# A change to a kernel

A Trainium2 kernel in raw Bass. Each change is traced through the code before it is run; then its result is given, and at the end why.

## The inputs

From the reference program:

~~~python
D_MODEL = 1024
BATCH = 1
SEQ = 1024
DEPTH = 1
CHUNK = 64
Q_BLOCK = 128
MEM_LEN = 256
POOL_WIDTH = D_MODEL
POOL_WINDOWS = (2, 4, 8, 16)
POOL_GROUPS = len(POOL_WINDOWS)
POOL_GROUP_DIM = POOL_WIDTH // POOL_GROUPS
DIFF_HEADS = 8
DIFF_HEAD_DIM = 64
DIFF_WIDTH = DIFF_HEADS * 2 * DIFF_HEAD_DIM
LAMBDA_INIT_BASE = 0.8
LAMBDA_INIT_AMP = 0.6
LAMBDA_INIT_RATE = 0.3
REL_BUCKETS = 32
REL_MAX_DIST = 128
CROSS_HEADS = 4
CROSS_HEAD_DIM = D_MODEL // CROSS_HEADS
D_FF = 4 * D_MODEL
IN_WIDTH = POOL_WIDTH + 3 * DIFF_WIDTH
EPS = 1e-6
NEG_INF = -1e30
kernel_name = "hybrid_pool_diffattn_gated_encoder"
_drawn_inputs = setup_inputs
def setup_inputs(seed: int = 0) -> dict:
    key = jax.random.key(seed)
    ks = jax.random.split(key, 32)
    f32 = jnp.float32
    def nrm(k, shape, fan_in):
        return jax.random.normal(k, shape, f32) * (fan_in ** -0.5)
    def gain(k, shape):
        return 1.0 + 0.05 * jax.random.normal(k, shape, f32)
    L = DEPTH
    return {
        "x": jax.random.normal(ks[0], (BATCH, SEQ, D_MODEL), f32),
        "mem": jax.random.normal(ks[1], (BATCH, MEM_LEN, D_MODEL), f32),
        "norm_mix_g": gain(ks[2], (L, D_MODEL)),
        "w_in": nrm(ks[3], (L, D_MODEL, IN_WIDTH), D_MODEL),
        "w_pool_group": nrm(ks[4], (L, POOL_GROUPS, POOL_GROUP_DIM, POOL_GROUP_DIM), POOL_GROUP_DIM),
        "pool_scale": gain(ks[5], (L, POOL_WIDTH)),
        "w_a_proj": nrm(ks[6], (L, POOL_WIDTH, D_MODEL), POOL_WIDTH),
        "lambda_q1": 0.1 * jax.random.normal(ks[7], (L, DIFF_HEAD_DIM), f32),
        "lambda_k1": 0.1 * jax.random.normal(ks[8], (L, DIFF_HEAD_DIM), f32),
        "lambda_q2": 0.1 * jax.random.normal(ks[9], (L, DIFF_HEAD_DIM), f32),
        "lambda_k2": 0.1 * jax.random.normal(ks[10], (L, DIFF_HEAD_DIM), f32),
        "subln_g": gain(ks[11], (L, 2 * DIFF_HEAD_DIM)),
        "rel_bias": 0.1 * jax.random.normal(ks[12], (REL_BUCKETS, DIFF_HEADS), f32),
        "w_b_proj": nrm(ks[13], (L, DIFF_WIDTH, D_MODEL), DIFF_WIDTH),
        "w_gate": nrm(ks[14], (L, D_MODEL, 2 * D_MODEL), D_MODEL),
        "b_gate": 0.01 * jax.random.normal(ks[15], (L, 2 * D_MODEL), f32),
        "w_out": nrm(ks[16], (L, D_MODEL, D_MODEL), D_MODEL),
        "norm_cross_g": gain(ks[17], (L, D_MODEL)),
        "norm_mem_g": gain(ks[18], (L, D_MODEL)),
        "w_cq": nrm(ks[19], (L, D_MODEL, D_MODEL), D_MODEL),
        "w_ckv": nrm(ks[20], (L, D_MODEL, 2 * D_MODEL), D_MODEL),
        "w_co": nrm(ks[21], (L, D_MODEL, D_MODEL), D_MODEL),
        "norm_mlp_g": gain(ks[22], (L, D_MODEL)),
        "w_ff1": nrm(ks[23], (L, D_MODEL, D_FF), D_MODEL),
        "w_ff2": nrm(ks[24], (L, D_FF, D_MODEL), D_FF),
        "final_norm_g": gain(ks[25], (D_MODEL,)),
    }
def setup_inputs(seed=0):
    import zlib
    import numpy as np
    out = dict(_drawn_inputs(seed))
    spreads = {}
    factors = {'lambda_k1': 200.0,
     'lambda_q2': 8.0,
     'lambda_k2': 8.0,
     'subln_g': 2.698,
     'b_gate': 8.0,
     'norm_cross_g': 8.0,
     'norm_mem_g': 8.0,
     'lambda_q1': 64.0,
     'norm_mlp_g': 6.488}
    for name, (base, spread) in spreads.items():
        noise = np.random.default_rng([zlib.crc32(name.encode()), seed]).standard_normal(out[name].shape)
        drawn = base * np.exp(spread * noise) if base else spread * noise
        out[name] = __import__('jax').numpy.asarray(drawn.astype(out[name].dtype))
    for name, factor in factors.items():
        out[name] = (out[name] * factor).astype(out[name].dtype)
    return out
~~~

## The kernel

This version passes the check below. Parts that the changes do not touch are left out, as marked.

~~~python
from contextlib import ExitStack
import concourse.bass as bass
from concourse import mybir
F32 = mybir.dt.float32
F32R = mybir.dt.float32r
ALU = mybir.AluOpType
ACT = mybir.ActivationFunctionType
AX = mybir.AxisListType
P = 128
S = 1024
D = 1024
KT = D // P
ST = S // P
HALF = 512
HEADS = 8
DH = 64
# ... lines 17 to 22 stand in the diff
LAMBDA_INIT = 0.8 - 0.6
NEG = -1e30
BW = S + P
BL = BW + P
ZP = 16
J_QKV = 0
J_MIXB = J_QKV + 3 * HEADS
J_U = J_MIXB + 2 * KT
J_GRP = J_U + KT
# ... lines 32 to 43 left out
H_CQ = H_OUT + 2 * KT
H_CKV = H_CQ + 2 * KT
H_CA = H_CKV + 2 * KT
# ... lines 47 to 49 left out
def build(nc, x, mem, norm_mix_g, w_in, w_pool_group, pool_scale, w_a_proj,
# ... lines 51 to 54 left out
    with ctx:
        origin = (nc.sbuf_base + 63) // 64 * 64
        sizes = {}
        def at(name, shape, dt, offset):
            n = 4
            for s in shape[1:]:
                n *= s
            sizes[name] = (offset, offset + n)
            return nc.alloc_sbuf_tensor_at(name, shape, dt, offset=origin + offset)
        K = 1024
        RX, RY, RR, RW, RL = 0, 64 * K, 128 * K, 160 * K, 184 * K
        XH = at("x_hi", [P, KT, S], F32R, RX)
        XL = at("x_lo", [P, KT, S], F32R, RX + 32 * K)
        YH = at("y_hi", [P, KT, S], F32R, RY)
# ... lines 69 to 75 left out
        WL = at("w_lo", [P, 2, KT, P], F32R, RW + 16 * K)
        o = RL
        def small(name, shape, dt=F32):
            nonlocal o
            t = at(name, shape, dt, o)
            o = (sizes[name][1] + 31) // 32 * 32
            return t
        RB = small("rstd_rows", [P, S])
        IDN = small("ident", [P, P])
        ONES = small("ones", [P, 8])
        GV = small("gains", [P, 5, KT])
        PSC = small("pool_scales", [P, KT])
        BG = small("gate_bias", [P, 2 * KT])
        GSUB = small("subln", [P, 2])
        SS = small("sum_squares", [P, 8])
        VAR = small("variance", [P, 8])
        SQR = small("root", [P, 8])
        R8 = small("rstd", [P, 8])
        LAM = small("lambda_parts", [P, 8])
# ... lines 95 to 112 stand in the diff
        BST = at("bias_rows", [P, 2, BL], F32, RY + 6 * K)
        XSQ = at("x_squared", [P, D], F32, RY + 20 * K)
        TBL = at("bias_table", [32, HEADS], F32, RY + 5 * K)
        LV = at("lambda_vectors", [P, 4, DH], F32, RY + 24 * K)
        GT = at("gate_in", [P, 2, HALF], F32, LFREE)
        GS = at("gate", [P, 2, HALF], F32, LFREE + 4 * K)
# ... lines 119 to 122 left out
        PL = at("pooled", [P, S], F32, LFREE + 12 * K + 192)
# ... lines 124 to 127 left out
        CQ32 = at("cq_full", [P, 2, HALF], F32, LFREE)
        MN = at("mem_natural", [P, 2, D], F32, LFREE + 8 * K)
        MSQ = at("mem_squared", [P, D], F32, LFREE + 4 * K)
        MTH = at("mem_t_hi", [P, KT, MEM], F32R, RY)
        MTL = at("mem_t_lo", [P, KT, MEM], F32R, RY + 8 * K)
        CKH = at("ck_hi", [P, KT, MEM], F32R, RY + 16 * K)
# ... lines 134 to 145 stand in the diff
        OUTT = at("out_natural", [P, 2, D], F32, RY + 32 * K)
        top = max(v[1] for v in sizes.values())
        assert origin + top <= nc.sbuf_top, (origin, top, nc.sbuf_top)
        bias_scratch = nc.dram_tensor("bias_scratch", (HEADS, P * (BL + 1)), F32, kind="Internal").ap()
        def bank(name, n=1):
            return ctx.enter_context(nc.psum_tensor(name, [P, n * 512], F32))
        G = [bank("half0"), bank("half1")]
        SC = bank("score_banks", 2)
        TP = bank("transpose_banks", 2)
        OP = bank("out_bank")
        NB = bank("stats_bank")
        XB = [TP[:, 0:HALF], TP[:, HALF:S], G[0][:, :], G[1][:, :]]
        MB = [TP[:, 0:HALF], TP[:, HALF:S], SC[:, 0:HALF], SC[:, HALF:S]]
        def sem(name):
            return ctx.enter_context(nc.semaphore(name))
        w_loaded = [sem("w_loaded_even"), sem("w_loaded_odd")]
        w_hi_split = sem("w_hi_split")
        w_split = sem("w_split")
        half_done = sem("half_done")
        half_read = sem("half_read")
# ... lines 166 to 177 left out
        rows_read = sem("rows_read")
# ... lines 179 to 184 left out
        lam_exp = sem("lam_exp")
        lam_step = sem("lam_step")
# ... lines 187 to 192 stand in the diff
        recip_done = sem("recip_done")
        p1_scaled = sem("p1_scaled")
        probs_ready = sem("probs_ready")
        probs_t_ready = sem("probs_t_ready")
        probs_t_hi = sem("probs_t_hi")
        probs_t_read = sem("probs_t_read")
        vt_ready = sem("vt_ready")
# ... lines 200 to 203 left out
        out_squared = sem("out_squared")
# ... lines 205 to 229 left out
        mem_scaled = sem("mem_scaled")
        mt_ready = sem("mt_ready")
# ... lines 232 to 238 stand in the diff
        cs_ready = sem("cs_ready")
        cs_max = sem("cs_max")
        cs_neg = sem("cs_neg")
        cs_exp = sem("cs_exp")
        cs_recip = sem("cs_recip")
        cp_ready = sem("cp_ready")
        cpt_ready = sem("cpt_ready")
# ... lines 246 to 252 stand in the diff
        e_sq = sem("e_sq")
        e_acc = sem("e_acc")
# ... lines 255 to 259 left out
        N_CONST = 16
        def cols(w, c0):
# ... lines 262 to 267 stand in the diff
            sp.dma_start(OH[:], bucket_onehot).then_inc(const_loaded, 16)
            sp.dma_start(TBL[:], rel_bias).then_inc(const_loaded, 16)
            sp.dma_start(IDN[:], identity).then_inc(const_loaded, 16)
# ... lines 271 to 371 left out
        def _(pool):
            nc.gpsimd.memset(BT[:], 8 * NEG).then_inc(mask_set, 1)
            def split(slot, t, loaded, freed):
                pool.wait_ge(w_loaded[slot], loaded)
                if freed is not None:
                    pool.wait_ge(half_done, freed)
                own_wait(nc.gpsimd.tensor_scalar(WH[:, slot], WR[:, slot], 1.0, 1.0, ALU.mult,
                                                 ALU.mult), mask_set, 1).then_inc(w_hi_split, 1)
# ... lines 380 to 388 stand in the diff
                split(j, J_GRP + j, 16 * (J_GRP // 2) + 64, H_GRP - 2 + 2 * j)
            extra = 48
            def splits(t0, t1, h0, per_job, first2):
                for j in range(2):
                    split(j, t0 + j, 16 * (t0 // 2) + 16 + extra, first2[j])
# ... lines 394 to 401 left out
        def _(pe):
            mm = nc.tensor.matmul
            def job_half(slot, hf, ah, al, ks=range(KT), ready=None, fresh=True):
                r = slice(hf * HALF, (hf + 1) * HALF)
                acc = G[hf][:, :]
                for k in ks:
# ... lines 408 to 411 left out
                    ins = mm(acc, WL[:, slot, k, :], ah[:, k, r], start=False, stop=(k == KT - 1))
# ... lines 413 to 459 left out
            def stats(sq, t0=0, n=ST):
                for t in range(n):
                    ins = mm(NB[:, t0 + t:t0 + t + 1], sq[:, t * P:(t + 1) * P], ONES[:, 0:1], start=True,
                             stop=True)
                ins.then_inc(stats_ready, 1)
# ... lines 465 to 479 left out
            def v_transposes(h):
                pe.wait_ge(half_read, 6 * h + 6)
                pe.wait_ge(probs_t_read, 8 * h)
                for t in range(ST):
                    ins = nc.tensor.transpose(TP[:, t * P:(t + 1) * P], VT[:, t * P:(t + 1) * P], IDN[:])
                ins.then_inc(vt_ready, 1)
            def scores(h, q, m):
# ... lines 487 to 493 stand in the diff
                    w = min(HALF, kl - c)
                    mm(SC[:, c:c + w], QA[:, m, q * P:(q + 1) * P], KH[:, m, c:c + w], start=True, stop=False)
                    ins = mm(SC[:, c:c + w], QA[:, m, q * P:(q + 1) * P], KL[:, m, c:c + w],
                             start=False, stop=True)
                ins.then_inc(scores_ready, 1)
            def probs_t(h, q):
                nb = 2 * (q // 2 + 1)
                pe.wait_ge(probs_ready, 8 * h + q + 1)
                pe.wait_ge(probs_t_read, 8 * h + q)
# ... lines 503 to 509 stand in the diff
                pe.wait_ge(probs_t_read, 8 * h + 2 * g + 2)
                pe.wait_ge(out_read, 4 * h + g)
                for t in range(nb):
                    mm(OP[:, 0:2 * P], VH[:, t, :], ATH[:, t, :], start=(t == 0), stop=False)
                    mm(OP[:, 0:2 * P], VH[:, t, :], ATL[:, t, :], start=False, stop=False)
                    ins = mm(OP[:, 0:2 * P], VL[:, t, :], ATH[:, t, :], start=False, stop=(t == nb - 1))
                ins.then_inc(out_ready, 1)
            def piece(par, h, i):
                jn, c = divmod(i, 8)
                slot = (par + jn) % 2
                hf, kk = divmod(c, 4)
                if c in (0, 4):
                    start_half(3 * (h + 1) + jn if c == 0 else None, 6 * (h + 1) + 2 * jn + hf)
                job_half(slot, hf, XH, XL, ks=[2 * kk, 2 * kk + 1])
# ... lines 524 to 545 stand in the diff
                fill[4]()
                pe.wait_ge(out_squared, 4 * h + 4)
                stats(SQO, 4, 4)
# ... lines 549 to 553 left out
                pe.wait_ge(rows_read, 2 * h + 3)
# ... lines 555 to 627 left out
            for k in range(KT):
                if k >= 4:
                    pe.wait_ge(mt_lo, k - 3)
                for t in range(2):
                    ins = nc.tensor.transpose(MB[k % 4][:, t * P:(t + 1) * P], MN[:, t, k * P:(k + 1) * P], IDN[:])
                ins.then_inc(mt_ready, 1)
            def mem_job(slot, t, H, ready=None):
                start_half(t, H)
                for k in range(KT):
                    if ready:
                        ready(k)
                    acc = G[slot][:, 0:MEM]
                    mm(acc, WH[:, slot, k, :], MTH[:, k, :], start=(k == 0), stop=False)
                    mm(acc, WH[:, slot, k, :], MTL[:, k, :], start=False, stop=False)
                    ins = mm(acc, WL[:, slot, k, :], MTH[:, k, :], start=False, stop=(k == KT - 1))
# ... lines 643 to 648 left out
            for k in range(KT):
                if k == 0:
                    pe.wait_ge(half_read, H_CKV + 2 * KT)
                if k % 4 == 0 and k:
                    pe.wait_ge(cv_lo, 2)
                for t in range(2):
                    c = t * HALF + (k % 4) * P
# ... lines 656 to 706 stand in the diff
            with pe.Fori(1, KT // 2) as i:
                for j in range(2):
# ... lines 709 to 738 left out
        def _(act):
# ... lines 740 to 753 left out
            for hf in range(2):
                for k in range(KT):
                    act.wait_ge(xt_ready, n + 1)
                    A(XH[:, k, hf * HALF:(hf + 1) * HALF], XB[n % 4], ACT.Copy,
                      scale=GV[:, 0, k:k + 1]).then_inc(xt_hi, 1)
# ... lines 759 to 765 left out
            def k_splits(h):
                act.wait_ge(half_read, 6 * h + 4)
                for m in range(2):
                    r = slice(m * DH, (m + 1) * DH)
                    rr = slice((1 - m) * DH, (2 - m) * DH)
                    A(KH[r, m, :], K32[r, :], ACT.Copy).then_inc(qk_hi, 1)
                    A(KH[rr, m, :], K32[r, :], ACT.Copy).then_inc(qk_hi, 1)
            act.wait_ge(bias_stored[0], 16 * HEADS // 2)
            act.wait_ge(bias_stored[1], 16 * HEADS // 2)
            act.wait_ge(x_sq, ST)
            q_splits(0)
            k_splits(0)
# ... lines 778 to 784 stand in the diff
                act.wait_ge(probs_t_ready, 8 * h + q + 1)
                if q % 2 == 0:
                    if q:
                        act.wait_ge(out_ready, 4 * h + q // 2)
                    else:
                        act.wait_ge(out_ready, 4 * h)
                j = q % 2
                nc.scalar.copy(ATH[:, 0:nb, j * P:(j + 1) * P],
                               TP[:, 0:nb * P].rearrange("p (t c) -> p t c", c=P)).then_inc(probs_t_hi, 1)
            def out_square(h, g):
# ... lines 795 to 798 left out
                own_wait(A(SQO[:, j * 2 * P:(j + 1) * 2 * P], O32[:, bass.ds(h, 1), g * 2 * P:(g + 1) * 2 * P],
                           ACT.Square), x_sq, ST).then_inc(out_squared, 1)
            def head(h, more):
                act.wait_ge(vt_ready, h + 1)
                act.wait_ge(out_ready, 4 * h)
                nc.scalar.copy(VH[:].rearrange("p t c -> p (t c)"), TP[:, 0:S]).then_inc(v_hi_done, 1)
                for q in range(ST):
                    exps(h, q, 0)
                    if q >= 2:
                        probs_hi(h, q - 2)
# ... lines 809 to 815 stand in the diff
                probs_hi(h, 7)
                if more:
# ... lines 818 to 854 left out
            for n in range(KT):
                for hf in range(2):
                    act.wait_ge(half_read, H_CQ + 2 * n + hf + 1)
                    A(XH[:, n, hf * HALF:(hf + 1) * HALF], CQ32[:, hf, :], ACT.Copy).then_inc(cq_hi, 1)
            for t in range(2):
                act.wait_ge(mem_loaded, 32)
                act.wait_ge(half_read, H_CKV)
                if t:
                    act.wait_ge(mem_sq, t)
                A(MSQ[:], MN[:, t, :], ACT.Square, accum_out=SS[:, t:t + 1]).then_inc(mem_sq, 1)
            root(N_CROSS + 1)
            for k in range(KT):
# ... lines 867 to 905 stand in the diff
            root(N_CROSS + 2)
            def ff_chunk(c):
                for n in range(KT):
                    for hf in range(2):
                        i = c * 16 + (2 * n + hf)
                        act.wait_ge(half_read, c * 32 + (H_MLP + 2 * n + hf + 1))
                        act.wait_ge(f_lo, i - 1 if n else c * 16)
                        A(SF[:, hf, :], TF[:, hf, :], ACT.Square).then_inc(f_sq, 1)
# ... lines 914 to 932 left out
        def _(dve):
# ... lines 934 to 955 left out
            for i in range(2):
                V.tensor_tensor_reduce(out=LV[:, 2 * i, :], in0=LV[:, 2 * i, :], in1=LV[:, 2 * i + 1, :],
                                       scale=1.0, scalar=0.0, op0=ALU.mult, op1=ALU.add,
                                       accum_out=LAM[:, i:i + 1]).then_inc(lam_dot, 1)
# ... lines 960 to 967 left out
            for hf in range(2):
                for k in range(KT):
                    dve.wait_ge(xt_hi, n + 1)
                    r = slice(hf * HALF, (hf + 1) * HALF)
                    V.scalar_tensor_tensor(out=XL[:, k, r], in0=XB[n % 4], scalar=GV[:, 0, k:k + 1],
                                           in1=XH[:, k, r].bitcast(F32), op0=ALU.mult,
                                           op1=ALU.subtract).then_inc(xt_read, 1)
                    n += 1
            rows(1)
            dve.wait_ge(rows_read, 2)
            def take(dst, hf, H):
# ... lines 979 to 990 stand in the diff
                    r = slice(m * DH, (m + 1) * DH)
                    rr = slice((1 - m) * DH, (2 - m) * DH)
                    dve.wait_ge(qk_hi, 6 * h + m + 1)
                    for c in range(2):
                        hs = slice(c * HALF, (c + 1) * HALF)
                        V.tensor_tensor(QA[rr, m, hs], Q32[r, hs], QA[r, m, hs].bitcast(F32),
# ... lines 997 to 1017 stand in the diff
                if q == 0 and m == 0:
# ... lines 1019 to 1026 stand in the diff
            def combine(h, q):
                kl = 2 * P * (q // 2 + 1)
                s = q % 2
                n = 8 * h + q
# ... lines 1031 to 1041 stand in the diff
                j = q % 2
                dve.wait_ge(probs_t_hi, 8 * h + q + 1)
                V.tensor_tensor(ATL[:, 0:nb, j * P:(j + 1) * P],
                                TP[:, 0:nb * P].rearrange("p (t c) -> p t c", c=P),
                                ATH[:, 0:nb, j * P:(j + 1) * P].bitcast(F32),
                                ALU.subtract).then_inc(probs_t_read, 1)
            def take_out(h, g):
                dve.wait_ge(out_ready, 4 * h + g + 1)
                V.tensor_scalar(O32[:, bass.ds(h, 1), g * 2 * P:(g + 1) * 2 * P], OP[:, 0:2 * P], 1.0, None,
                                ALU.mult).then_inc(out_read, 1)
            def head(h, more):
                dve.wait_ge(v_hi_done, h + 1)
                V.tensor_tensor(VL[:].rearrange("p t c -> p (t c)"), TP[:, 0:S],
                                VH[:].rearrange("p t c -> p (t c)").bitcast(F32),
# ... lines 1056 to 1080 stand in the diff
                if more:
                    k_los(h + 1, 1)
                    take_v(h + 1, 0)
# ... lines 1084 to 1200 left out
            for n in range(KT):
                for hf in range(2):
# ... lines 1203 to 1207 left out
                    V.tensor_tensor(XL[:, n, r], CQ32[:, hf, :], XH[:, n, r].bitcast(F32),
                                    ALU.subtract).then_inc(cq_lo, 1)
# ... lines 1210 to 1212 left out
            for t in range(2):
                V.tensor_scalar(MN[:, t, :], MN[:, t, :], R8[:, t:t + 1], None, ALU.mult).then_inc(mem_scaled, 1)
            for k in range(KT):
                dve.wait_ge(mt_hi, k + 1)
                V.scalar_tensor_tensor(out=MTL[:, k, :], in0=MB[k % 4][:, 0:MEM], scalar=GV[:, 2, k:k + 1],
# ... lines 1218 to 1230 stand in the diff
            for r_ in range(2):
                for t in range(2):
                    dve.wait_ge(cv_hi, 2 * r_ + t + 1)
# ... lines 1234 to 1290 stand in the diff
            for n in range(KT):
                for hf in range(2):
                    add_half(n, hf, H_CO + 2 * n + hf)
                    dve.wait_ge(half_read, H_CO + 2 * n + hf + 1)
                    h_parts(2 * KT + 2 * n + hf, n, hf, 3)
            dve.wait_ge(stats_ready, 2 * HEADS + 2)
# ... lines 1297 to 1348 left out
def own_wait(instruction, semaphore, value):
    instruction._wait_ge(semaphore, value)
    return instruction
N_CROSS = 2 + HEADS
def residual_static(act, A, nc, n, H, gain, c0, HT, YH, GV, SQ, half_read, h_hi, h_acc, h_sq):
    for hf in range(2):
# ... lines 1355 to 1384 left out
~~~

## The check

Each version is built for the chip and then run in the instruction-level simulator with its race detector on. The run must end, and the outputs must be finite and agree with the reference within bounds. A version can fail by a data race, a semaphore race, a deadlock, NaN or inf, wrong values, a read of memory that it has not written, or a refusal by the build. The simulator fills memory that was never written with NaN and refuses most reads of bytes that still belong to an earlier tile.

## Change 1, to the kernel above

~~~diff
--- before.py
+++ after.py
@@ -17,6 +17,7 @@
 MEM = 256
 CHEADS = 4
 CDH = D // CHEADS
+CSTEPS = CHEADS * ST // 2
 CHUNKS = 4
 GROUPS = 4
 EPS = 1e-6
@@ -95,18 +96,20 @@
         FIX = small("window_fixes", [P, GROUPS, 16])
         SMX = small("softmax_rows", [P, 3, 2, 2])
         NM, LS, RL2 = SMX[:, 0], SMX[:, 1], SMX[:, 2]
+        CMX = small("cross_maxima", [P, 2, 2])
         LFREE = o
         QA = at("q_stack", [P, 2, S], F32R, RY)
         KH = at("k_hi_twice", [P, 2, S], F32R, RY + 8 * K)
         KL = at("k_lo_twice", [P, 2, S], F32R, RY + 16 * K)
         ATH = at("probs_t_hi", [P, ST, 2 * P], F32R, RY + 24 * K)
         ATL = at("probs_t_lo", [P, ST, 2 * P], F32R, RY + 32 * K)
-        SP_ = at("scores", [P, 2, 2, S], F32, RY + 40 * K)
-        VH = at("v_hi", [P, ST, P], F32R, RY + 56 * K)
-        VL = at("v_lo", [P, ST, P], F32R, RY + 60 * K)
+        PM0 = at("scores_map0", [P, 3, S], F32, RY + 40 * K)
+        PM1 = at("scores_map1", [P, 2, S], F32, RY + 52 * K)
+        VH = at("v_hi", [P, ST, P], F32R, RY + 60 * K)
+        VL = at("v_lo", [P, ST, P], F32R, LFREE + 8 * K)
         Q32 = at("q_full", [P, S], F32, LFREE)
         K32 = at("k_full", [P, S], F32, LFREE + 4 * K)
-        VT = at("v_t", [P, S], F32, LFREE + 8 * K)
+        VT = at("v_t", [P, S], F32, LFREE)
         BT = at("bias_tile", [P, BW], F32, LFREE + 12 * K)
         SQO = at("out_squared", [P, HALF], F32, LFREE + 12 * K + BW * 4)
         OH = at("onehot", [32, BL], F32, RY)
@@ -134,12 +137,10 @@
         CKL = at("ck_lo", [P, KT, MEM], F32R, RY + 24 * K)
         CVH = at("cv_hi", [P, 2, D], F32R, RY + 32 * K)
         CVL = at("cv_lo", [P, 2, D], F32R, RY + 40 * K)
-        CT32 = at("ckv_full", [P, 2, MEM], F32, RY + 48 * K)
         CVT = at("cv_t", [P, KT, MEM], F32, RY + 50 * K)
-        CP = at("cross_probs", [P, 2, MEM], F32, RY + 58 * K)
+        CP = at("cross_probs", [P, 2, 2 * MEM], F32, RY + 58 * K)
         PTH = at("cross_probs_t_hi", [P, 2, S], F32R, LFREE)
         PTL = at("cross_probs_t_lo", [P, 2, S], F32R, LFREE + 8 * K)
-        CO32 = at("cross_out", [P, 2, HALF], F32, RY + 60 * K)
         TF = at("ff_relu", [P, 2, HALF], F32, LFREE)
         SF = at("ff_squared", [P, 2, HALF], F32, LFREE + 4 * K)
         HG = at("h_gained", [P, KT, S], F32, RY)
@@ -187,6 +188,7 @@
         const_set = sem("const_set")
         qk_hi = sem("qk_hi")
         qk_lo = sem("qk_lo")
+        k_lo_copied = sem("k_lo_copied")
         scores_ready = sem("scores_ready")
         scores_read = sem("scores_read")
         exp_done = sem("exp_done")
@@ -232,7 +234,6 @@
         mt_hi = sem("mt_hi")
         mt_lo = sem("mt_lo")
         ck_hi = sem("ck_hi")
-        ck_lo = sem("ck_lo")
         cvt_ready = sem("cvt_ready")
         cv_hi = sem("cv_hi")
         cv_lo = sem("cv_lo")
@@ -246,7 +247,6 @@
         cpt_hi = sem("cpt_hi")
         cpt_lo = sem("cpt_lo")
         co_hi = sem("co_hi")
-        co_lo = sem("co_lo")
         f_sq = sem("f_sq")
         f_hi = sem("f_hi")
         f_lo = sem("f_lo")
@@ -262,6 +262,8 @@
             return w[:, c0:c0 + P].rearrange("(k p) n -> p k n", p=P)
         w_in_, w_gate_, w_out_, w_a_, w_b_ = w_in[0], w_gate[0], w_out[0], w_a_proj[0], w_b_proj[0]
         w_cq_, w_ckv_, w_co_, w1_, w2_ = w_cq[0], w_ckv[0], w_co[0], w_ff1[0], w_ff2[0]
+        def block_scores(q, m):
+            return PM0[:, q % 3, :] if m == 0 else PM1[:, q % 2, :]
         block = ctx.enter_context(nc.Block())
         @block.sync
         def _(sp):
@@ -380,9 +382,29 @@
                 pool.wait_ge(w_hi_split, t + 1)
                 nc.gpsimd.tensor_tensor(WL[:, slot], WR[:, slot], WH[:, slot].bitcast(F32),
                                         ALU.subtract).then_inc(w_split, 1)
+            def k_lo_copy(h):
+                pool.wait_ge(w_split, 3 * h + 3)
+                for m in range(2):
+                    r = slice(m * DH, (m + 1) * DH)
+                    rr = slice((1 - m) * DH, (2 - m) * DH)
+                    pool.wait_ge(qk_hi, 6 * h + 2 * m + 4)
+                    nc.gpsimd.tensor_tensor(KL[rr, m, :], K32[r, :], KH[r, m, :].bitcast(F32),
+                                            ALU.subtract).then_inc(k_lo_copied, 1)
+                    pool.wait_ge(k_lo_copied, 2 * h + m + 1)
             for j in range(2):
                 split(j, j, 16, None)
-            with pool.Fori(1, J_GRP // 2) as i:
+            split(0, 2, 32, 2)
+            k_lo_copy(0)
+            with pool.Fori(0, (HEADS - 2) // 2) as i:
+                for e in range(6):
+                    split((1 + e) % 2, 6 * i + 3 + e, 48 * i + 16 * ((3 + e) // 2) + 16, 12 * i + 4 + 2 * e)
+                    if e == 2:
+                        k_lo_copy(2 * i + 1)
+                k_lo_copy(2 * i + 2)
+            for t in range(3 * (HEADS - 1), 3 * HEADS):
+                split(t % 2, t, 16 * (t // 2) + 16, 2 * t - 2)
+            k_lo_copy(HEADS - 1)
+            with pool.Fori(J_MIXB // 2, J_GRP // 2) as i:
                 for j in range(2):
                     split(j, 2 * i + j, 16 * i + 16, 4 * i + 2 * j - 2)
             for j in range(2):
@@ -487,7 +509,8 @@
                 g = q // 2
                 pe.wait_ge(scores_read, 16 * h + 2 * q + m)
                 if q == 0:
-                    pe.wait_ge(qk_lo, 8 * h + 8)
+                    pe.wait_ge(qk_lo, 6 * h + 6)
+                    pe.wait_ge(k_lo_copied, 2 * h + 2)
                     pe.wait_ge(qk_hi, 6 * h + 6)
                 kl = 2 * P * (g + 1)
                 for c in range(0, kl, HALF):
@@ -503,7 +526,7 @@
                 if q == 0:
                     pe.wait_ge(v_split, h + 1)
                 for t in range(nb):
-                    ins = nc.tensor.transpose(TP[:, t * P:(t + 1) * P], SP_[:, q % 2, 0, t * P:(t + 1) * P], IDN[:])
+                    ins = nc.tensor.transpose(TP[:, t * P:(t + 1) * P], PM0[:, q % 3, t * P:(t + 1) * P], IDN[:])
                 ins.then_inc(probs_t_ready, 1)
             def attend(h, g):
                 nb = 2 * (g + 1)
@@ -524,22 +547,25 @@
             def head(h, par, more):
                 v_transposes(h)
                 for q in range(ST):
-                    for m in range(2):
-                        scores(h, q, m)
-                        if more:
-                            piece(par, h, 2 * q + m)
-                        if m == 0 and q >= 3 and q % 2 == 1:
-                            attend(h, (q - 3) // 2)
-                    if q == ST - 1:
-                        pe.wait_ge(rows_read, 2 * h + 2)
-                        pe.wait_ge(out_squared, 4 * h + 2)
-                        stats(SQO, 0, 4)
-                    if q >= 1:
-                        probs_t(h, q - 1)
+                    scores(h, q, 0)
+                    if q >= 2:
+                        probs_t(h, q - 2)
+                    if more:
+                        piece(par, h, 2 * q)
+                    scores(h, q, 1)
+                    if q >= 4 and q % 2 == 0:
+                        attend(h, q // 2 - 2)
+                    if more:
+                        piece(par, h, 2 * q + 1)
                 fill = [(lambda i=i: piece(par, h, 16 + i)) if more else (lambda: None) for i in range(8)]
+                probs_t(h, ST - 2)
                 fill[0]()
+                attend(h, 2)
                 fill[1]()
                 probs_t(h, ST - 1)
+                pe.wait_ge(rows_read, 2 * h + 2)
+                pe.wait_ge(out_squared, 4 * h + 2)
+                stats(SQO, 0, 4)
                 fill[2]()
                 fill[3]()
                 attend(h, 3)
@@ -656,51 +682,53 @@
                     ins = nc.tensor.transpose(TP[:, c:c + P], CVT[:, k, t * P:(t + 1) * P], IDN[:])
                 if k % 4 == 3:
                     ins.then_inc(cvt_ready, 1)
-            def cross_scores(c, cq0, q):
-                n = 8 * c + q
-                if n >= 2:
-                    pe.wait_ge(cs_exp, n - 1)
-                acc = SC[:, (q % 2) * HALF:(q % 2) * HALF + MEM]
-                for d in range(2):
+            def cross_scores(s):
+                c, j = divmod(s, 4)
+                if s >= 2:
+                    pe.wait_ge(cs_exp, 2 * s - 2)
+                for qq in range(2):
+                    q = 2 * j + qq
+                    acc = SC[:, (s % 2) * HALF + qq * MEM:(s % 2) * HALF + (qq + 1) * MEM]
                     a = slice(q * P, (q + 1) * P)
-                    kk = 2 * c + d
-                    mm(acc, XH[:, kk, a], CKH[:, kk, :], start=(d == 0), stop=False)
-                    mm(acc, XH[:, kk, a], CKL[:, kk, :], start=False, stop=False)
-                    ins = mm(acc, XL[:, kk, a], CKH[:, kk, :], start=False, stop=(d == 1))
+                    for d in range(2):
+                        kk = 2 * c + d
+                        mm(acc, XH[:, kk, a], CKH[:, kk, :], start=(d == 0), stop=False)
+                        mm(acc, XH[:, kk, a], CKL[:, kk, :], start=False, stop=False)
+                        ins = mm(acc, XL[:, kk, a], CKH[:, kk, :], start=False, stop=(d == 1))
                 ins.then_inc(cs_ready, 1)
-            def cross_probs_t(c, q):
-                n = 8 * c + q
-                pe.wait_ge(cp_ready, n + 1)
-                if n >= 2:
-                    pe.wait_ge(cpt_lo, n - 1)
+            def cross_probs_t(s):
+                pe.wait_ge(cp_ready, 2 * s + 2)
+                if s >= 2:
+                    pe.wait_ge(cpt_lo, s - 1)
                 for t in range(2):
-                    b = (q % 2) * HALF + t * P
-                    ins = nc.tensor.transpose(TP[:, b:b + P], CP[:, q % 2, t * P:(t + 1) * P], IDN[:])
+                    for qq in range(2):
+                        b = (s % 2) * HALF + t * MEM + qq * P
+                        ins = nc.tensor.transpose(TP[:, b:b + P],
+                                                  CP[:, s % 2, qq * MEM + t * P:qq * MEM + (t + 1) * P], IDN[:])
                 ins.then_inc(cpt_ready, 1)
-            pe.wait_ge(ck_lo, KT)
+            def cross_out(v):
+                c, hf, dt = v // 4, v // 2 % 2, v % 2
+                pe.wait_ge(cpt_lo, 4 * c + 2 * hf + 2)
+                pe.wait_ge(half_read, H_CA + v - 1)
+                r = slice(hf * HALF, (hf + 1) * HALF)
+                cc = slice((2 * c + dt) * P, (2 * c + dt + 1) * P)
+                for t in range(2):
+                    mm(G[v % 2][:, :], CVH[:, t, cc], PTH[:, t, r], start=(t == 0), stop=False)
+                    mm(G[v % 2][:, :], CVH[:, t, cc], PTL[:, t, r], start=False, stop=False)
+                    ins = mm(G[v % 2][:, :], CVL[:, t, cc], PTH[:, t, r], start=False, stop=(t == 1))
+                ins.then_inc(half_done, 1)
+            pe.wait_ge(half_read, H_CKV + KT)
             pe.wait_ge(cq_lo, 2 * KT)
             pe.wait_ge(cv_lo, 4)
-            H = H_CA
-            for c in range(CHEADS):
-                for q in range(ST):
-                    cross_scores(c, 2 * c, q)
-                    if q:
-                        cross_probs_t(c, q - 1)
-                cross_probs_t(c, ST - 1)
-                pe.wait_ge(cpt_lo, 8 * c + 8)
-                for dt in range(2):
-                    for hf in range(2):
-                        pe.wait_ge(half_read, H - 1)
-                        r = slice(hf * HALF, (hf + 1) * HALF)
-                        cc = slice((2 * c + dt) * P, (2 * c + dt + 1) * P)
-                        for t in range(2):
-                            mm(G[hf][:, :], CVH[:, t, cc], PTH[:, t, r], start=(t == 0), stop=False)
-                            mm(G[hf][:, :], CVH[:, t, cc], PTL[:, t, r], start=False, stop=False)
-                            ins = mm(G[hf][:, :], CVL[:, t, cc], PTH[:, t, r], start=False, stop=(t == 1))
-                        ins.then_inc(half_done, 1)
-                        H += 1
+            for s in range(CSTEPS + 3):
+                if s < CSTEPS:
+                    cross_scores(s)
+                if 0 < s <= CSTEPS:
+                    cross_probs_t(s - 1)
+                if s >= 3:
+                    cross_out(s - 3)
             jobs(J_CO, H_CO, KT // 2, XH, XL,
-                 first=lambda hf, k: pe.wait_ge(co_lo, 2 * k + hf + 1))
+                 first=lambda hf, k: pe.wait_ge(half_read, H_CA + 4 * (k // 2) + 2 * hf + k % 2 + 1))
             normed_first_job(J_MLP, H_MLP, N_CROSS + 2, 2 * N_CROSS,
                              lambda hf, k: pe.wait_ge(h_lo, 2 * KT + 2 * k + hf + 1), 4 * KT)
             job(1, J_MLP + 1, H_MLP + 2, YH, YL)
@@ -778,7 +806,8 @@
             def exps(h, q, m):
                 kl = 2 * P * (q // 2 + 1)
                 act.wait_ge(scores_read, 16 * h + 2 * q + m + 1)
-                A(SP_[:, q % 2, m, 0:kl], SP_[:, q % 2, m, 0:kl], ACT.Exp, scale=-1.0,
+                p = block_scores(q, m)[:, 0:kl]
+                A(p, p, ACT.Exp, scale=-1.0,
                   bias=NM[:, q % 2, m:m + 1], accum_out=LS[:, q % 2, m:m + 1]).then_inc(exp_done, 1)
             def probs_hi(h, q):
                 nb = 2 * (q // 2 + 1)
@@ -809,7 +838,7 @@
                     exps(h, q, 1)
                     if q >= 4 and q % 2 == 0:
                         out_square(h, q // 2 - 2)
-                probs_hi(h, 6)
+                probs_hi(h, ST - 2)
                 if more:
                     q_splits(h + 1)
                 out_square(h, 2)
@@ -867,39 +896,38 @@
                 act.wait_ge(mt_ready, k + 1)
                 A(MTH[:, k, :], MB[k % 4][:, 0:MEM], ACT.Copy, scale=GV[:, 2, k:k + 1]).then_inc(mt_hi, 1)
             for k in range(KT):
-                act.wait_ge(half_read, H_CKV + k + 1)
-                A(CKH[:, k, :], CT32[:, k % 2, :], ACT.Copy).then_inc(ck_hi, 1)
+                act.wait_ge(half_done, H_CKV + k + 1)
+                A(CKH[:, k, :], G[k % 2][:, 0:MEM], ACT.Copy).then_inc(ck_hi, 1)
             for r in range(2):
                 act.wait_ge(cvt_ready, r + 1)
                 for t in range(2):
                     nc.scalar.copy(CVH[:, t, r * HALF:(r + 1) * HALF],
                                    TP[:, t * HALF:(t + 1) * HALF]).then_inc(cv_hi, 1)
-            def cross_probs_hi(n):
-                c, q = divmod(n, ST)
-                act.wait_ge(cpt_ready, n + 1)
-                if q == 0 and c:
-                    act.wait_ge(half_done, H_CA + 4 * c)
-                b = (q % 2) * HALF
-                nc.scalar.copy(PTH[:, :, q * P:(q + 1) * P],
-                               TP[:, b:b + MEM].rearrange("p (t c) -> p t c", c=P)).then_inc(cpt_hi, 1)
-            def cross_out_hi(c, i):
-                dt, hf = divmod(i, 2)
-                act.wait_ge(half_read, H_CA + 4 * c + i + 1)
-                A(XH[:, 2 * c + dt, hf * HALF:(hf + 1) * HALF], CO32[:, i % 2, :], ACT.Copy).then_inc(co_hi, 1)
-            for c in range(CHEADS):
-                for q in range(ST):
-                    n = 8 * c + q
-                    act.wait_ge(cs_neg, n + 1)
-                    if n >= 2:
-                        act.wait_ge(cpt_ready, n - 1)
-                    A(CP[:, q % 2, :], SC[:, (q % 2) * HALF:(q % 2) * HALF + MEM], ACT.Exp,
-                      scale=CDH ** -0.5, bias=NM[:, q % 2, 0:1],
-                      accum_out=LS[:, q % 2, 0:1]).then_inc(cs_exp, 1)
-                    if q:
-                        cross_probs_hi(n - 1)
-                cross_probs_hi(8 * c + 7)
-                for i in range(4):
-                    cross_out_hi(c, i)
+            def cross_probs_hi(s):
+                c, j = divmod(s, 4)
+                act.wait_ge(cpt_ready, s + 1)
+                if c:
+                    act.wait_ge(half_done, H_CA + 4 * (c - 1) + 2 * (j // 2) + 2)
+                b = (s % 2) * HALF
+                nc.scalar.copy(PTH[:, :, j * 2 * P:(j + 1) * 2 * P],
+                               TP[:, b:b + HALF].rearrange("p (t c) -> p t c", t=2)).then_inc(cpt_hi, 1)
+            for s in range(CSTEPS + 3):
+                if 0 < s <= CSTEPS:
+                    cross_probs_hi(s - 1)
+                if s < CSTEPS:
+                    act.wait_ge(cs_neg, s + 1)
+                    if s >= 2:
+                        act.wait_ge(cpt_ready, s - 1)
+                    for qq in range(2):
+                        b = (s % 2) * HALF + qq * MEM
+                        A(CP[:, s % 2, qq * MEM:(qq + 1) * MEM], SC[:, b:b + MEM], ACT.Exp,
+                          scale=CDH ** -0.5, bias=NM[:, s % 2, qq:qq + 1],
+                          accum_out=LS[:, s % 2, qq:qq + 1]).then_inc(cs_exp, 1)
+                if s >= 3:
+                    v = s - 3
+                    c, hf, dt = v // 4, v // 2 % 2, v % 2
+                    act.wait_ge(half_done, H_CA + v + 1)
+                    A(XH[:, 2 * c + dt, hf * HALF:(hf + 1) * HALF], G[v % 2][:, :], ACT.Copy).then_inc(co_hi, 1)
             for n in range(KT):
                 residual_static(act, A, nc, n, H_CO + 2 * n, 3, 2 * KT + 2 * n, HT, YH, GV, SQ, half_read, h_hi,
                                 h_acc, h_sq)
@@ -979,12 +1007,14 @@
                 dve.wait_ge(half_done, H + hf + 1)
                 V.tensor_tensor(dst, G[hf][:, :], RB[:, hf * HALF:(hf + 1) * HALF], ALU.mult).then_inc(half_read, 1)
             def take_q(h, hf):
-                dve.wait_ge(qk_lo, 8 * h)
+                dve.wait_ge(vt_ready, h)
                 take(Q32[:, hf * HALF:(hf + 1) * HALF], hf, 6 * h)
             def take_k(h, hf):
+                dve.wait_ge(k_lo_copied, 2 * h)
+                dve.wait_ge(qk_lo, 6 * h)
                 take(K32[:, hf * HALF:(hf + 1) * HALF], hf, 6 * h + 2)
             def take_v(h, hf):
-                dve.wait_ge(vt_ready, h)
+                dve.wait_ge(qk_lo, 6 * h + 4)
                 take(VT[:, hf * HALF:(hf + 1) * HALF], hf, 6 * h + 4)
             def q_los(h):
                 for m in range(2):
@@ -997,21 +1027,18 @@
                                         ALU.subtract).then_inc(qk_lo, 1)
             def k_los(h, m):
                 r = slice(m * DH, (m + 1) * DH)
-                rr = slice((1 - m) * DH, (2 - m) * DH)
                 dve.wait_ge(qk_hi, 6 * h + 2 + 2 * m + 2)
                 V.tensor_tensor(KL[r, m, :], K32[r, :], KH[r, m, :].bitcast(F32),
                                 ALU.subtract).then_inc(qk_lo, 1)
-                V.tensor_tensor(KL[rr, m, :], K32[r, :], KH[r, m, :].bitcast(F32),
-                                ALU.subtract).then_inc(qk_lo, 1)
             take_q(0, 0)
             take_q(0, 1)
+            q_los(0)
             take_k(0, 0)
             take_k(0, 1)
+            k_los(0, 0)
+            k_los(0, 1)
             take_v(0, 0)
             take_v(0, 1)
-            q_los(0)
-            k_los(0, 0)
-            k_los(0, 1)
             def bias_scores(h, q, m):
                 kl = 2 * P * (q // 2 + 1)
                 c0 = S - P - q * P
@@ -1019,8 +1046,11 @@
                     dve.wait_ge(bias_loaded, 32 * h + 32)
                     dve.wait_ge(mask_set, 1)
                 dve.wait_ge(scores_ready, 16 * h + 2 * q + m + 1)
-                dve.wait_ge(probs_t_ready, 8 * h + q - 1 if q else 8 * h)
-                own_wait(V.tensor_tensor_reduce(out=SP_[:, q % 2, m, 0:kl], in0=SC[:, 0:kl],
+                if m == 0:
+                    dve.wait_ge(probs_t_ready, 8 * h + q - 2 if q >= 3 else 8 * h)
+                else:
+                    dve.wait_ge(probs_ready, 8 * h + q - 1 if q >= 2 else 8 * h)
+                own_wait(V.tensor_tensor_reduce(out=block_scores(q, m)[:, 0:kl], in0=SC[:, 0:kl],
                                                 in1=BT[:, c0:c0 + kl], scale=-(float(DH) ** -0.5), scalar=3e38,
                                                 op0=ALU.add, op1=ALU.min, accum_out=NM[:, q % 2, m:m + 1]),
                          mask_set, 1).then_inc(scores_read, 1)
@@ -1031,11 +1061,11 @@
                 dve.wait_ge(exp_done, 2 * n + 2)
                 V.reciprocal(RL2[:, s, :], LS[:, s, :]).then_inc(recip_done, 1)
                 dve.wait_ge(recip_done, n + 1)
-                V.tensor_scalar(SP_[:, s, 1, 0:kl], SP_[:, s, 1, 0:kl], RL2[:, s, 1:2], LAM[:, 5:6], ALU.mult,
+                p0, p1 = block_scores(q, 0)[:, 0:kl], block_scores(q, 1)[:, 0:kl]
+                V.tensor_scalar(p1, p1, RL2[:, s, 1:2], LAM[:, 5:6], ALU.mult,
                                 ALU.mult).then_inc(p1_scaled, 1)
                 dve.wait_ge(p1_scaled, n + 1)
-                V.scalar_tensor_tensor(out=SP_[:, s, 0, 0:kl], in0=SP_[:, s, 0, 0:kl], scalar=RL2[:, s, 0:1],
-                                       in1=SP_[:, s, 1, 0:kl], op0=ALU.mult,
+                V.scalar_tensor_tensor(out=p0, in0=p0, scalar=RL2[:, s, 0:1], in1=p1, op0=ALU.mult,
                                        op1=ALU.add).then_inc(probs_ready, 1)
             def probs_lo(h, q):
                 nb = 2 * (q // 2 + 1)
@@ -1056,25 +1086,25 @@
                                 ALU.subtract).then_inc(v_split, 1)
                 for q in range(ST):
                     bias_scores(h, q, 0)
+                    if q >= 1:
+                        combine(h, q - 1)
+                    bias_scores(h, q, 1)
                     if q >= 2:
                         probs_lo(h, q - 2)
                     if q >= 4 and q % 2 == 0:
                         take_out(h, q // 2 - 2)
-                    if q >= 1:
-                        combine(h, q - 1)
                     if more and q in (2, 4):
                         take_q(h + 1, q // 2 - 1)
                     if more and q == 6:
                         take_k(h + 1, 0)
-                    bias_scores(h, q, 1)
-                combine(h, ST - 1)
                 if more:
                     take_k(h + 1, 1)
-                probs_lo(h, 6)
-                take_out(h, 2)
+                combine(h, ST - 1)
+                probs_lo(h, ST - 2)
                 if more:
                     q_los(h + 1)
-                probs_lo(h, 7)
+                take_out(h, 2)
+                probs_lo(h, ST - 1)
                 if more:
                     k_los(h + 1, 0)
                 take_out(h, 3)
@@ -1218,13 +1248,9 @@
                                        in1=MTH[:, k, :].bitcast(F32), op0=ALU.mult,
                                        op1=ALU.subtract).then_inc(mt_lo, 1)
             for k in range(KT):
-                if k >= 2:
-                    dve.wait_ge(ck_lo, k - 1)
-                dve.wait_ge(half_done, H_CKV + k + 1)
-                V.tensor_copy(CT32[:, k % 2, :], G[k % 2][:, 0:MEM]).then_inc(half_read, 1)
                 dve.wait_ge(ck_hi, k + 1)
-                V.tensor_tensor(CKL[:, k, :], CT32[:, k % 2, :], CKH[:, k, :].bitcast(F32),
-                                ALU.subtract).then_inc(ck_lo, 1)
+                V.tensor_tensor(CKL[:, k, :], G[k % 2][:, 0:MEM], CKH[:, k, :].bitcast(F32),
+                                ALU.subtract).then_inc(half_read, 1)
             for k in range(KT):
                 dve.wait_ge(half_done, H_CKV + KT + k + 1)
                 V.tensor_copy(CVT[:, k, :], G[k % 2][:, 0:MEM]).then_inc(half_read, 1)
@@ -1234,57 +1260,48 @@
                     c = slice(r_ * HALF, (r_ + 1) * HALF)
                     V.tensor_tensor(CVL[:, t, c], TP[:, t * HALF:(t + 1) * HALF], CVH[:, t, c].bitcast(F32),
                                     ALU.subtract).then_inc(cv_lo, 1)
-            def cross_max(n):
-                q = n % ST
-                dve.wait_ge(cs_ready, n + 1)
-                V.reduce_max(NM[:, q % 2, 1:2], SC[:, (q % 2) * HALF:(q % 2) * HALF + MEM], AX.X).then_inc(cs_max, 1)
-                dve.wait_ge(cs_max, n + 1)
-                if n >= 2:
-                    dve.wait_ge(cs_exp, n - 1)
-                V.tensor_scalar(NM[:, q % 2, 0:1], NM[:, q % 2, 1:2], -(CDH ** -0.5), None,
+            def cross_max(s):
+                b = (s % 2) * HALF
+                dve.wait_ge(cs_ready, s + 1)
+                V.reduce_max(CMX[:, s % 2, :], SC[:, b:b + HALF].rearrange("p (q c) -> p q c", q=2),
+                             AX.X).then_inc(cs_max, 1)
+                dve.wait_ge(cs_max, s + 1)
+                V.tensor_scalar(NM[:, s % 2, :], CMX[:, s % 2, :], -(CDH ** -0.5), None,
                                 ALU.mult).then_inc(cs_neg, 1)
-            def cross_norm(n):
-                q = n % ST
-                dve.wait_ge(cs_exp, n + 1)
-                V.reciprocal(RL2[:, q % 2, 0:1], LS[:, q % 2, 0:1]).then_inc(cs_recip, 1)
-                dve.wait_ge(cs_recip, n + 1)
-                V.tensor_scalar(CP[:, q % 2, :], CP[:, q % 2, :], RL2[:, q % 2, 0:1], None,
-                                ALU.mult).then_inc(cp_ready, 1)
-            def cross_probs_lo(n):
-                q = n % ST
-                b = (q % 2) * HALF
-                dve.wait_ge(cpt_hi, n + 1)
-                V.tensor_tensor(PTL[:, :, q * P:(q + 1) * P], TP[:, b:b + MEM].rearrange("p (t c) -> p t c", c=P),
-                                PTH[:, :, q * P:(q + 1) * P].bitcast(F32), ALU.subtract).then_inc(cpt_lo, 1)
-            H = H_CA
-            for c in range(CHEADS):
-                for q in range(ST):
-                    n = 8 * c + q
-                    cross_max(n)
-                    if q:
-                        cross_norm(n - 1)
-                    if q >= 2:
-                        cross_probs_lo(n - 2)
-                cross_norm(8 * c + 7)
-                cross_probs_lo(8 * c + 6)
-                cross_probs_lo(8 * c + 7)
-                for i in range(4):
-                    dt, hf = divmod(i, 2)
-                    m = 4 * c + i
+            def cross_norm(s):
+                dve.wait_ge(cs_exp, 2 * s + 2)
+                V.reciprocal(RL2[:, s % 2, :], LS[:, s % 2, :]).then_inc(cs_recip, 1)
+                dve.wait_ge(cs_recip, s + 1)
+                for qq in range(2):
+                    p = CP[:, s % 2, qq * MEM:(qq + 1) * MEM]
+                    V.tensor_scalar(p, p, RL2[:, s % 2, qq:qq + 1], None, ALU.mult).then_inc(cp_ready, 1)
+            def cross_probs_lo(s):
+                j = s % 4
+                b = (s % 2) * HALF
+                dve.wait_ge(cpt_hi, s + 1)
+                V.tensor_tensor(PTL[:, :, j * 2 * P:(j + 1) * 2 * P],
+                                TP[:, b:b + HALF].rearrange("p (t c) -> p t c", t=2),
+                                PTH[:, :, j * 2 * P:(j + 1) * 2 * P].bitcast(F32),
+                                ALU.subtract).then_inc(cpt_lo, 1)
+            for s in range(CSTEPS + 3):
+                if s < CSTEPS:
+                    cross_max(s)
+                if 0 < s <= CSTEPS:
+                    cross_probs_lo(s - 1)
+                if s < CSTEPS:
+                    cross_norm(s)
+                if s >= 3:
+                    v = s - 3
+                    c, hf, dt = v // 4, v // 2 % 2, v % 2
                     r = slice(hf * HALF, (hf + 1) * HALF)
-                    dve.wait_ge(half_done, H + 1)
-                    if m >= 2:
-                        dve.wait_ge(co_lo, m - 1)
-                    V.tensor_copy(CO32[:, hf, :], G[hf][:, :]).then_inc(half_read, 1)
-                    dve.wait_ge(co_hi, m + 1)
-                    V.tensor_tensor(XL[:, 2 * c + dt, r], CO32[:, hf, :], XH[:, 2 * c + dt, r].bitcast(F32),
-                                    ALU.subtract).then_inc(co_lo, 1)
-                    H += 1
+                    dve.wait_ge(co_hi, v + 1)
+                    V.tensor_tensor(XL[:, 2 * c + dt, r], G[v % 2][:, :], XH[:, 2 * c + dt, r].bitcast(F32),
+                                    ALU.subtract).then_inc(half_read, 1)
             def add_half(n, hf, H):
                 r = slice(hf * HALF, (hf + 1) * HALF)
                 dve.wait_ge(half_done, H + 1)
                 V.tensor_tensor(HT[:, n, r], G[hf][:, :], HT[:, n, r], ALU.add).then_inc(half_read, 1)
-            dve.wait_ge(cpt_lo, 32)
+            dve.wait_ge(cpt_lo, CSTEPS)
             dve.wait_ge(half_done, H_CO)
             V.memset(ACC[:], 0.0).then_inc(acc_zeroed, 1)
             dve.wait_ge(acc_zeroed, 2)
~~~

### Trace

1. Hunks in order.
   - `CSTEPS` = 4*8//2 = 16.
   - `CMX` is new. `SP_` splits into `PM0` (3 slots) and `PM1` (2 slots). `VH`, `VL` and `VT` move.
   - `CT32` and `CO32` go, and `CP` widens.
   - `k_lo_copied` is new; `ck_lo` and `co_lo` go. `block_scores` is new.
   - Pool: `k_lo_copy`, and the split loop is unrolled by head.
   - PE: score waits, `PM0` in `probs_t`, a new order in `head`, and the cross part in steps of two blocks.
   - ACT: `exps`, `probs_hi(h, ST - 2)`, direct reads of G, and cross steps.
   - DVE: takes, `k_los`, `bias_scores`, `combine`, head order, CKL from G, and cross steps.

2. Layout.
   - `PM0` takes RY+40K..52K, `PM1` 52..60K and `VH` 60..64K.
   - `VL` takes LFREE+8..12K, below `BT` at 12K. `VT` now lies on `Q32`.
   - `CVT` is 50..58K and `CP` 58..62K. None of these overlap while live; `VT`/`Q32` share bytes (step 5).

3. Space, in bytes.
   - Smalls: 4096+512+32+160+32+64+32+5*32+256+64 = 5408, and `CMX` makes 5440.
   - LFREE = 188416+5440 = 193856. `SQO` ends at 193856+12288+4608+2048 = 212800.
   - Active 229376 less scratch 16384 is 212992, so at most 192 remain, less what else lies below the origin or is held at the top. Some tensors at LFREE are left out. The growth is 32 bytes, and only an unseen tensor within 32 bytes of the top would break it.

4. Pool split numbers. The old rule is loaded 16*(t//2)+16 and freed 2t-2.
   - t=2: 32 and 2, matching.
   - i=0, e=0: t=3, slot 1, loaded 32, freed 4. i=1, e=3: t=12, slot 0, loaded 48+48+16=112, freed 22; the rule gives 112 and 22. i=2, e=5: t=20, loaded 176, freed 38, matching.
   - Then t = 21..23, and the Fori goes from 12 to 24.
   - Copies come in order 0; 1,2; 3,4; 5,6; 7. `w_split, 3 * h + 3` is reached each time: h=2i+1 needs 6i+6, and the splits through t=6i+5 give it.

5. Does `k_lo_copy` read finished data, and does anything overwrite it?
   - qk_hi counts 2 for q and 4 for k. `6 * h + 2 * m + 4` gives 6h+4 and 6h+6, after both KH writes of that m.
   - K32 is ordered by `act.wait_ge(half_read, 6 * h + 4)`.
   - The overwrite by `take_k(h+1)` waits `k_lo_copied, 2 * h` for the new h, so both copies are done. KH's overwrite lies behind that take.
   - KL[rr] for h+1 could meet PE's scores of h. It needs qk_hi from k_splits(h+1), hence `take_k(h+1, 1)`, which follows bias_scores(7,1) and its `scores_ready` wait. Ordered.
   - `VT` over `Q32`: `take_v` waits `qk_lo, 6 * h + 4`, the four q_los results. `take_q` of the next head waits `vt_ready, h`. Both directions close.
   - GpSimd reads partitions r and writes rr, all in SBUF. The Trainium skill describes cores serving native partitions and does not settle a shifted output, so some doubt about the operand stays.

6. Can the copy in Pool's stream stall PE?
   - For head 1 it stands after split t=5, which `fill` needs, so PE's pieces for jobs 3, 4 and 5 are supplied. Its wait, qk_hi 12, needs `take_k(1,1)`, whose half comes from piece 15 at q=7.
   - At the start, `q_los(0)` now precedes `take_k(0)`. It needs ACT's q_splits(0), behind `bias_stored`. Those stores' lines are left out; no printed line makes them need take_k.

7. Score buffers.
   - `PM0[q%3]` at q=3 reuses slot 0, and waits probs_t_ready 8h+1, which is probs_t(0). At q=7 it waits 8h+5, which is probs_t(4). For q<3 it waits 8h, the whole earlier head.
   - `PM1[q%2]` waits probs_ready 8h+q-1, which is combine(q-2).
   - NM and LS of q-2 were consumed before combine(q-2) finished, through exp_done and recip_done.

8. Head deadlock, middle trip q=4.
   - PE: scores(4,0), probs_t(2), scores(4,1), attend(0).
   - DVE: bias(4,0) waits probs_t_ready 8h+2, available. combine(3) waits exps of 3, already issued. Then bias(4,1), and probs_lo(2) waits ACT.
   - ACT: probs_hi(2) waits out_ready 4h+1, attend(0), which needs probs_lo(1) and bias(4,0) before it. No cycle.

9. Head tail.
   - PE: probs_t(6), attend(2), probs_t(7), stats, attend(3).
   - probs_hi(6) waits 4h+3, attend(2), which needs probs_t_read 8h+6 only. probs_t(7) needs probs_lo(6), which DVE issues before q_los.
   - If the unseen waits of `out_square(h, 2)` include the first stats, they need probs_t(7), not probs_hi(7), so this also closes.
   - `VL`: the next write follows `take_out(h, 3)`. After head 7 a later writer near LFREE+8K would be in left-out lines.

10. CK path.
    - ACT reads `G[k % 2]` after half_done, then DVE after ck_hi, then half_read frees the bank. The two engines never read it together.
    - PE waits half_read H_CKV+KT in place of ck_lo.

11. Cross scores and probabilities.
    - At s=2, cs_exp 2 means both exps of step 0 are done. The `start=True` of qq=1 clears the written bits of the bank, as the Trainium skill says in "PSUM — Partial Sum Buffer", but qq=0's group has finished and its data remain.
    - `reduce_max` on [P,2,256] gives [P,2]. NM reuse: cross_max(s) follows cross_norm(s-1), which waited cs_exp 2s. LS and RL2 follow the same way.
    - TP offset t*256+qq*128 matches the view with t=2 and c=256. `CP[s%2]` reuse waits cpt_ready s-1.

12. Cross output.
    - v=0 at s=3 needs cpt_lo 2. v=2 at s=5 needs 4. v=14 at s=17 needs 16, made at s=16.
    - G reuse waits half_read H_CA+v-1, the read of v-2.
    - PTH at s=4 (c=1, j=0) waits half_done H_CA+2, PE's v=1 at its trip 4. At s=6 it waits H_CA+4, v=3 at trip 6, while ACT asks at trip 7.
    - XH still holds queries. Does the output overwrite them early? v=0 writes after half_done H_CA+1, and PE issued cross_scores(3) before that, so c=0 is fully read. v=4 comes after s=7. XL follows co_hi.
    - CO job: k=3, hf=1 waits H_CA+4+2+1+1 = H_CA+8, which is v=7, correct. The last is H_CA+16. `cpt_lo, CSTEPS` is 16, also correct.

13. Weighing. No fault is found. The riskiest new access is Pool's write of `KL[rr, m, :]` beside PE's reads, closed by `pool.wait_ge(qk_hi, 6 * h + 2 * m + 4)` together with `pe.wait_ge(k_lo_copied, 2 * h + 2)`. What remains are the at most 192 bytes of space, the shifted GpSimd output and the left-out bias store order. The forecast is a pass.

Verdict before the run: it passes the check (chance of passing: 84 in 100).

### Result

The version passed the check.

## Why change 1 passed

A near version failed with a data race:

~~~text
RaceCondition: Serialization hazard (Pool instruction with Q7 core 4 writing SBUF partitions 64-79 then Pool instruction with Q7 core 0 writing SBUF partitions 64-79): the earlier instruction is Pool instruction #12 and engine Pool is only synchronized with Pool instructions through #11 when the current instruction issues; two Q7 cores both reading, or both writing, the same 16 SBUF partitions at the same time can corrupt data and hang the Pool engine (seen on trn2 hardware). Make the Pool engine wait for the earlier instruction's completion before it issues the current one.
Earlier instruction:
[cut]
~~~

From that version to this one:

~~~diff
--- before.py
+++ after.py
@@ -384,4 +384,5 @@
                                         ALU.subtract).then_inc(w_split, 1)
             def k_lo_copy(h):
+                pool.wait_ge(w_split, 3 * h + 3)
                 for m in range(2):
                     r = slice(m * DH, (m + 1) * DH)
@@ -390,4 +391,5 @@
                     nc.gpsimd.tensor_tensor(KL[rr, m, :], K32[r, :], KH[r, m, :].bitcast(F32),
                                             ALU.subtract).then_inc(k_lo_copied, 1)
+                    pool.wait_ge(k_lo_copied, 2 * h + m + 1)
             for j in range(2):
                 split(j, j, 16, None)
~~~

The easiest place to break is the new Pool instruction in `k_lo_copy`. For m=0 it reads `K32[r, :]` and `KH[r, m, :]` from partition 0 and writes `KL[rr, m, :]` from partition 64. Q7 cores are counted from an operand's start partition, so core 0 writes partitions 64-79. The instruction before it, the `WL[:, slot]` subtract of `split`, spans all partitions from 0, so its core 4 writes 64-79.

The near version lacked both waits of the diff, and the one that stands between these two writes is `pool.wait_ge(w_split, 3 * h + 3)`. Its message names exactly core 4 writing 64-79, then core 0 writing 64-79. The pair is likely that subtract in `split(0, 2, 32, 2)` and `k_lo_copy(0)`.

The value is exact: the copies for heads 0, 1, 2 and 7 follow splits 2, 5, 8 and 23, needing 3, 6, 9 and 24. On the far side, `pool.wait_ge(k_lo_copied, 2 * h + m + 1)` makes the next full-height `split` wait for the shifted copy. No version that lacks only one of the two waits is shown.

The rule on two cores sharing 16 partitions comes from the message. The GPSIMD reference adds that consecutive Pool instructions are no barrier between cores.

On a chip. No chip run of this version is shown, and a pass in the simulator leaves that open.

The trace in hindsight. The forecast was right, but its reasons only partly reach the real risk. One detail is false: step 9 says that attend(2) needs `probs_t_read` 8h+6 only, while `attend` also waits `pe.wait_ge(out_read, 4 * h + g)`, here 4h+2. That count comes from `take_out(h, 1)`, which DVE issues at q=6, so the step's conclusion stands. Step 4 recounted the `w_split` values correctly, 3 to 24, yet treated the wait only as something that must be reached, not as what separates the cores. Step 5 raised the shifted output and left it open. Step 13 credited `qk_hi` and the PE wait, which order the copy with ACT and PE but, for head 0, not with the neighbouring Pool instructions.

The pass settles for the build the margin of at most 192 bytes of step 3, and for the simulator the shifted output of step 5 and the bias stores of step 6, which rested on left-out lines. The unseen waits in step 9 and the later writer of `VL` caused no failure either.

To carry over. When a change adds a Pool instruction whose operand starts at a partition other than its neighbours', count the Q7 cores from each operand's start, and look for an exact completion wait both before and after it.
